# A change to a kernel

A Trainium2 kernel in raw Bass. Each change is traced through the code before it is run; then its result is given, and at the end why.

## The inputs

From the reference program:

~~~python
D_MODEL = 1024
BATCH = 1
SEQ = 256
DEPTH = 2
CONV_DIM = 512
CONV_WIDTH = 31
SB_HEADS = 8
SB_HEAD_DIM = 64
SB_DIM = SB_HEADS * SB_HEAD_DIM
SB_BLOCK = 128
GLA_HEADS = 4
GLA_DK = 128
GLA_DV = 128
GLA_KDIM = GLA_HEADS * GLA_DK
GLA_VDIM = GLA_HEADS * GLA_DV
GLA_GATE_RANK = 16
GLA_GATE_TAU = 16.0
GLA_CHUNK = 64
N_BRANCH = 3
IN_SIZES = (2 * CONV_DIM, 3 * SB_DIM, GLA_KDIM, GLA_KDIM, GLA_VDIM, GLA_VDIM, GLA_GATE_RANK, N_BRANCH * D_MODEL)
IN_COLS = 2 * CONV_DIM + 3 * SB_DIM + 2 * GLA_KDIM + 2 * GLA_VDIM + GLA_GATE_RANK + N_BRANCH * D_MODEL
D_FF = 2816
N_EXPERTS = 8
TOP_K = 2
D_FF_EXPERT = 3584
N_ADA = 6
EPS = 1e-6
kernel_name = 'hybrid_gated_conv_stickbreak_gla_moe'
_drawn_inputs = setup_inputs
def setup_inputs(seed: int = 0) -> dict:
    key = jax.random.key(seed)
    ks = iter(jax.random.split(key, 40))
    def nrm(shape, scale):
        return jax.random.normal(next(ks), shape, jnp.float32) * scale
    def gain(shape):
        return 1.0 + nrm(shape, 0.02)
    L = DEPTH
    ND = (DEPTH + 1) // 2
    NM = DEPTH // 2
    return {
        'x': nrm((BATCH, SEQ, D_MODEL), 1.0),
        'c': nrm((BATCH, D_MODEL), 1.0),
        'ada_w': nrm((L, D_MODEL, N_ADA * D_MODEL), 0.5 * D_MODEL ** -0.5),
        'ada_b': nrm((L, N_ADA * D_MODEL), 0.02),
        'mix_pre_g': gain((L, D_MODEL)),
        'mix_post_g': gain((L, D_MODEL)),
        'ffn_pre_g': gain((L, D_MODEL)),
        'ffn_post_g': gain((L, D_MODEL)),
        'w_in': nrm((L, D_MODEL, IN_COLS), D_MODEL ** -0.5),
        'gla_a2': nrm((L, GLA_GATE_RANK, GLA_KDIM), GLA_GATE_RANK ** -0.5),
        'gla_a_b': nrm((L, GLA_KDIM), 0.02),
        'conv_dw': nrm((L, CONV_WIDTH, CONV_DIM), CONV_WIDTH ** -0.5),
        'conv_dw_b': nrm((L, CONV_DIM), 0.02),
        'conv_ln_g': gain((L, CONV_DIM)),
        'conv_ln_b': nrm((L, CONV_DIM), 0.02),
        'gla_norm_g': gain((L, GLA_VDIM)),
        'w_conv_out': nrm((L, CONV_DIM, D_MODEL), CONV_DIM ** -0.5),
        'w_sb_out': nrm((L, SB_DIM, D_MODEL), SB_DIM ** -0.5),
        'w_gla_out': nrm((L, GLA_VDIM, D_MODEL), GLA_VDIM ** -0.5),
        'w_o': nrm((L, D_MODEL, D_MODEL), D_MODEL ** -0.5),
        'ffn_w_gate': nrm((ND, D_MODEL, D_FF), D_MODEL ** -0.5),
        'ffn_w_up': nrm((ND, D_MODEL, D_FF), D_MODEL ** -0.5),
        'ffn_w_down': nrm((ND, D_FF, D_MODEL), D_FF ** -0.5),
        'router_w': nrm((NM, D_MODEL, N_EXPERTS), D_MODEL ** -0.5),
        'moe_w_gate': nrm((NM, N_EXPERTS, D_MODEL, D_FF_EXPERT), D_MODEL ** -0.5),
        'moe_w_up': nrm((NM, N_EXPERTS, D_MODEL, D_FF_EXPERT), D_MODEL ** -0.5),
        'moe_w_down': nrm((NM, N_EXPERTS, D_FF_EXPERT, D_MODEL), D_FF_EXPERT ** -0.5),
    }
def setup_inputs(seed=0):
    import zlib
    import numpy as np
    out = dict(_drawn_inputs(seed))
    spreads = {}
    factors = {'mix_post_g': 2.83,
     'ffn_post_g': 4.062,
     'gla_a_b': 8.0,
     'conv_dw_b': 4.358,
     'conv_ln_g': 3.386,
     'gla_norm_g': 8.0}
    for name, (base, spread) in spreads.items():
        noise = np.random.default_rng([zlib.crc32(name.encode()), seed]).standard_normal(out[name].shape)
        drawn = base * np.exp(spread * noise) if base else spread * noise
        out[name] = __import__('jax').numpy.asarray(drawn.astype(out[name].dtype))
    for name, factor in factors.items():
        out[name] = (out[name] * factor).astype(out[name].dtype)
    return out
~~~

## The kernel

This version passes the check below. Parts that the changes do not touch are left out, as marked.

~~~python
from contextlib import ExitStack
import concourse.bass as bass
import numpy as np
# ... lines 4 to 9 stand in the diff
ACT = mybir.ActivationFunctionType
P = 128
D = 1024
T = 256
DEPTH = 2
KC = D // P
CONV = 512
TAPS = 31
SB_HEADS, SB_DH = 8, 64
GLA_HEADS, GLA_D = 4, 128
CH = 64
RANK = 16
D_FF = 2816
# ... lines 23 to 31 stand in the diff
EU = 6 * FT
Z_UNITS = 18
# ... lines 34 to 49 left out
    for layer in range(DEPTH):
# ... lines 51 to 71 left out
POS = {u: n for n, u in enumerate(PLAN)}
# ... lines 73 to 79 left out
def slots():
    slot, freed, last = {}, {}, [-1] * 4
# ... lines 82 to 92 left out
        slot[u] = min(own, key=lambda i: last[i])
# ... lines 94 to 113 left out
A_SQ = A_Y + 4 * YW
A_SK = A_SQ + 1024
A_SV = A_SK + 1024
# ... lines 117 to 120 left out
A_ST = A_GG + 1024
A_CONST = A_ST + 2048
C_ID, C_ONES, C_LNEG, C_NEG = (A_CONST + P * i for i in range(4))
C_RS = A_ST + 1536
C_RT = C_RS + T
C_MOD = A_CONST + 4 * P
# ... lines 127 to 130 left out
def program(nc, x_t, vecs, c_row, glr_w, a2, router, stream, experts, out_t):
    with ExitStack() as ctx:
        def sb(name, shape, dt=F32):
            return ctx.enter_context(nc.sbuf_tensor(name, shape, dt))
        def sem(name):
            return ctx.enter_context(nc.semaphore(name))
        raw = sb("raw", [P, RAW, WORDS])
# ... lines 138 to 147 stand in the diff
        O = bank[5:7]
        M = bank[7]
        def area(at, *dims):
            n = int(np.prod(dims))
            v = ar[:, at:at + n]
# ... lines 153 to 157 left out
        def split_area(at, *dims):
            n = int(np.prod(dims))
            if len(dims) == 1:
                return acts[:, at:at + n]
            return acts[:, at:at + n].rearrange("p (a b) -> p a b", a=dims[0])
        def f32(ap):
            return ap.bitcast(F32)
# ... lines 165 to 178 left out
        stick_e = [area(A_ST + 512 * i, 2, T) for i in range(2)]
        stick_s = [area(A_ST + 1024 + 512 * i, 2, T) for i in range(2)]
        cum, gap, e_in, e_out = area(A_SQ, 4, T), area(A_SK, 4, T), area(A_SV, 4, T), area(A_ST, 4, T)
# ... lines 182 to 184 left out
        ident, ones = area(C_ID, P), area(C_ONES, P)
# ... lines 186 to 189 left out
        def mod(layer, i):
            at = C_MOD + 80 * layer + 8 * i
            return ar[:, at:at + 8]
        SH_M, SC_M, G_M, SH_F, SC_F, G_F, A_M, P_M, A_F, P_F = range(10)
        def vec(layer, name):
# ... lines 195 to 203 stand in the diff
        prod = [area(A_SQ, 2, T), area(A_SQ + 512, 2, T)]
        def bcast(row, n):
            return row.unsqueeze(1).to_broadcast([P, n, T])
        h_tok = area(A_GATES, 2 * D)
# ... lines 208 to 220 left out
        over, place8 = area(A_GQ + 140, 8), area(A_GQ + 148, 8)
        list_f, hits = area(A_GQ + 156, 8), area(A_GQ + 164, 8)
        slot_w = area(A_GQ + 180, 1)
        router_sb = area(A_GQ + 256, KC, N_EXP)
        index = sb("index", [P, 2, 8], U32)
        xe_hi, xe_lo = split_area(0, KC * P), split_area(1024, KC * P)
        ye_hi, ye_lo = split_area(2048, D), split_area(3072, D)
        sel_t = sb("selection_turned", [P, T], F32R)
        ae_hi = [split_area(4096 + 1024 * b, 512) for b in range(2)]
        ae_lo = [split_area(4096 + 1024 * b + 512, 512) for b in range(2)]
        merged = area(A_H, KC, T)
        def flat(buffer):
            return buffer.rearrange("p a b -> p (a b)")[:, 0:384]
        SCATTER = (bank[2], bank[3], bank[7], bank[4])
        FB = Z + O
        ADA_TURN = (3, 6, 9)
        loaded = [sem(f"unit_loaded_{i}") for i in range(RAW)]
        hi_written = sem("hi_written")
# ... lines 239 to 245 left out
        mods_ready = sem("mods_ready")
        dve_step, act_step, pool_step = sem("dve_step"), sem("act_step"), sem("pool_step")
# ... lines 248 to 257 stand in the diff
        ke_ready, sc_ready, ke_copied, sc_copied = (sem("k_end_turned"), sem("gla_scores_ready"),
                                                    sem("k_end_copied"), sem("gla_scores_copied"))
# ... lines 260 to 274 left out
        conv_taps, pool_taps, scans = sem("conv_taps"), sem("pool_conv_taps"), sem("scans")
# ... lines 276 to 296 left out
        for u in W_UNITS:
            if u[0] == "out" and mixer_place(u) % 3 != 1:
                at = (5, 6) if mixer_place(u) % 3 == 0 else (3, 4)
            else:
                n = {"out": 2, "down": 0}.get(u[0], 1)
                at = [(turn_of + j) % WBANKS for j in range(n)]
# ... lines 303 to 307 left out
        def two(ap):
            return ap.rearrange("p (a b) -> p a b", a=2)
# ... lines 310 to 312 left out
        def moe_unit(step, k, rounds=0):
# ... lines 314 to 326 left out
        def _(sp):
            def load(n, value, src):
                sp.wait_ge(raw_taken, value)
                sp.dma_start(raw[:, n % RAW, :], src).then_inc(loaded[n % RAW], 16)
            sp.dma_start(ar[:, C_VEC:C_VEC + N_VEC], vecs).then_inc(vec_loaded, 16)
            sp.dma_start(cond[0], c_row.to_broadcast([P, D])).then_inc(cond_loaded, 16)
            for n in range(RAW):
                sp.dma_start(raw[:, n, :], stream[n]).then_inc(loaded[n], 16)
# ... lines 335 to 358 left out
        def _(pool):
            pool.memset(neg, -1.0).then_inc(consts, 1)
            pool.memset(ones, 1.0).then_inc(consts, 1)
            pool.memset(ar[:, C_EPS:C_EPS + 8], EPS).then_inc(consts, 1)
# ... lines 363 to 368 stand in the diff
                    w = vec(layer, "conv_dw")[:, TAPS * 3 + k:TAPS * 3 + k + 1]
                    src, acc, product = ypad[:, 3, k:k + T], conv_acc[:, 3, :], conv_tmp[:, k % 2, :]
                    if k == 0:
                        pool.tensor_scalar(acc, src, w, vec(layer, "conv_dw_b")[:, 3:4],
                                           ALU.mult, ALU.add).then_inc(pool_taps, 1)
                        continue
                    if k > 1:
                        pool.wait_ge(pool_taps, TAPS * layer + k - 1)
                    pool.tensor_scalar(product, src, w, None, ALU.mult).then_inc(pool_products, 1)
                    products[0] += 1
                    pool.wait_ge(pool_products, products[0])
                    pool.wait_ge(pool_taps, TAPS * layer + k)
                    pool.tensor_tensor(acc, acc, product, ALU.add).then_inc(pool_taps, 1)
            for layer in range(DEPTH):
                if layer:
                    pool.wait_ge(ff_split, PAIRS)
                pool.dma_start(wglr, glr_w[layer]).then_inc(lr_loaded, 16)
# ... lines 386 to 402 stand in the diff
                pool.wait_ge(pool_step, layer + 1)
                pool.memset(both[0:CH, :, CH:P], 0.0).then_inc(sc_masked, 1)
                for q in range(4):
# ... lines 406 to 409 left out
                    pool.tensor_tensor(m, m, gates[:, 2 * q:2 * q + 2, :], ALU.add).then_inc(branch_added, 1)
# ... lines 411 to 414 left out
            pool.affine_select(tril, ones, [[1, P]], ALU.is_gt, 0.0, 0, -1).then_inc(moe_consts, 1)
        @block.scalar
        def _(act):
            steps, norms = [0], [0]
            def link(ins):
                steps[0] += 1
                ins.then_inc(act_step, 1)
                act.wait_ge(act_step, steps[0])
            def write_hi(u):
                slot = POS[u] % RAW
                act.wait_ge(loaded[slot], 16 * (POS[u] // RAW + 1))
                if FREED[u]:
                    act.wait_ge(consumed, FREED[u])
                act.activation(w_hi[SLOT[u]], raw[:, slot, :], ACT.Copy).then_inc(hi_written, 1)
# ... lines 429 to 450 left out
            def merged_high(layer, half):
                for q in (2 * half, 2 * half + 1):
                    act.wait_ge(merged_pair, 4 * layer + q + 1)
                    act.activation(h_hi[:, 2 * q:2 * q + 2, :], merged[:, 2 * q:2 * q + 2, :],
                                   ACT.Copy).then_inc(merged_hi, 1)
            def copy_unit(u, to, func=ACT.Copy, scale=1.0):
                act.wait_ge(consumed, WPOS[u] + 1)
                b = BANKS[u][0][0]
                act.activation(to, two(bank[b]), func, scale=scale).then_inc(bank_read[b], 1)
# ... lines 460 to 491 left out
            def stick_ln(layer, hh):
                n = layer * SB_HEADS + hh
                e = flat(stick_e[hh % 2])
                act.wait_ge(z_ready, n + 1)
                if hh >= 2:
                    act.wait_ge(o_ready, n - 1)
                else:
                    wait_read(act, ("z", layer, 3, 0))
                link(act.activation(e, Z[hh % 2][:, 0:384], ACT.Abs))
                link(act.activation(e, e, ACT.Exp, scale=-1.0))
                act.activation(e, e, ACT.Ln, bias=1.0).then_inc(ln_ready, 1)
            def stick_att(layer, hh):
                act.wait_ge(arg_ready, layer * SB_HEADS + hh + 1)
                act.activation(flat(stick_e[hh % 2]), Z[hh % 2][:, 0:384], ACT.Exp).then_inc(att_ready, 1)
            def log_a(layer, half):
                act.wait_ge(la_ready, 2 * layer + half + 1)
                if half == 0:
                    act.wait_ge(z_ready, SB_HEADS * (layer + 1))
                for k in range(2):
                    h = 2 * half + k
                    act.activation(cum[:, h, :], M[:, T * k:T * k + T], ACT.Abs,
                                   bias=vec(layer, "gla_a_b")[:, h:h + 1]).then_inc(la_read, 1)
                    act.activation(gap[:, h, :], M[:, T * k:T * k + T], ACT.Relu,
                                   bias=neg_b[:, h:h + 1], scale=-1.0).then_inc(la_read, 1)
            def hook(layer, i):
                if i == 1:
                    if layer:
# ... lines 519 to 524 stand in the diff
                if 0 <= i - 12 < SB_HEADS:
                    stick_att(layer, i - 12)
                if 0 <= i - 11 < SB_HEADS:
# ... lines 528 to 530 left out
                if i == 21:
                    log_a(layer, 1)
                    act.wait_ge(la_read, 8 * (layer + 1))
                    link(act.activation(cum, cum, ACT.Exp, scale=-1.0))
                    act.activation(cum, cum, ACT.Ln, bias=1.0).then_inc(soft_ready, 1)
                if i == 22:
                    act.wait_ge(cum_ready, layer + 1)
                    act.wait_ge(o_ready, SB_HEADS * (layer + 1))
                    act.activation(e_in, cum, ACT.Exp, scale=-1.0 / 16).then_inc(exp_ready, 1)
                    act.activation(e_out, cum, ACT.Exp, scale=1.0 / 16).then_inc(exp_ready, 1)
                    act.activation(gap, gap, ACT.Exp, scale=-1.0 / 16).then_inc(exp_ready, 1)
                if i == 24:
                    act.wait_ge(dec_ready, layer + 1)
                    for t in range(2):
                        act.wait_ge(ke_ready, 2 * layer + t + 1)
                        act.activation(ket[:, 512 * t:512 * t + 512], Z[t][:, :], ACT.Copy).then_inc(ke_copied, 1)
                    for t in range(2):
                        act.wait_ge(sc_ready, 2 * layer + t + 1)
                        act.activation(s_t[:, 512 * t:512 * t + 512], O[t][:, :], ACT.Copy).then_inc(sc_copied, 1)
                if i == 26:
                    for t in range(2):
                        act.wait_ge(go_ready, 2 * layer + t + 1)
                        act.activation(gla_o[:, 2 * t:2 * t + 2, :], two(O[t]), ACT.Copy).then_inc(go_copied, 1)
                        act.activation(gla_sq[:, 2 * t:2 * t + 2, :], two(O[t]), ACT.Square).then_inc(go_copied, 1)
                if i == 27:
                    if layer == 0:
                        act.wait_ge(go_ready, 2)
                        act.activation(cond[1], cond[0], ACT.Copy).then_inc(cond_ready, 1)
# ... lines 559 to 562 left out
                    act.activation(rt, Z[1][:, 0:T], ACT.Copy, scale=1.0 / CONV).then_inc(mean_copied, 1)
# ... lines 564 to 585 left out
            def dense_norm():
                root_ahead()
                for q in range(4):
# ... lines 589 to 592 left out
                    act.activation(squares[:, 2 * q:2 * q + 2, :], two(FB[q]),
# ... lines 594 to 602 left out
                shift(layer, SH_F, 2 * layer + 2, split_too=(layer == 0))
            def moe_hi(step, k, rounds=0):
                slot, landed, s, w = moe_unit(step, k, rounds)
                act.wait_ge(loaded[slot], landed)
                act.wait_ge(consumed, w - SPLIT)
                act.activation(w_hi[s], raw[:, slot, :], ACT.Copy).then_inc(hi_written, 1)
            act.wait_ge(vec_loaded, 16)
            act.wait_ge(cond_loaded, 16)
            act.activation(cond[0], cond[0], ACT.Silu).then_inc(cond_ready, 1)
            act.wait_ge(consts, 5)
            act.wait_ge(x_loaded, 16)
            norm_x(0)
            for layer in range(DEPTH):
# ... lines 616 to 627 left out
                if layer == 0:
                    for i, u in enumerate(FFN_UNITS):
# ... lines 630 to 648 left out
            for q in range(4):
                act.wait_ge(htok_turned, q + 1)
                act.activation(h_tok[:, 512 * q:512 * q + 512], (O[0], O[1], M, Z[1])[q][:, :],
                               ACT.Copy).then_inc(htok_copied, 1)
# ... lines 653 to 678 left out
            def tile_high(step, odd, t):
                act.wait_ge(turned, step * FT + t + 1)
                act.activation(ae_hi[odd], bank[4][:, :], ACT.Copy).then_inc(ae_hi_done, 1)
            def input_high(step, half):
                act.wait_ge(gathered, step * 2 + half + 1)
                act.activation(xe_hi[:, 512 * half:512 * half + 512], (bank[7], bank[2])[half][:, :],
                               ACT.Copy).then_inc(xe_hi_done, 1)
# ... lines 686 to 704 left out
        def _(dve):
            steps, norms = [0], [0]
            def link(ins):
                steps[0] += 1
                ins.then_inc(dve_step, 1)
                dve.wait_ge(dve_step, steps[0])
# ... lines 711 to 715 left out
            def add_ada(u):
# ... lines 717 to 721 left out
                for j in range(2):
                    w = raw[:, n % RAW, D * j:D * j + D]
                    at = C_MOD + 80 * layer + 16 * g + 8 * j + k
                    ins = dve.scalar_tensor_tensor(w, w, 1.0, cond[layer], ALU.mult, ALU.mult,
                                                   accum_out=ar[:, at:at + 1])
                ins.then_inc(raw_taken, 1)
            def finish_mods(layer, g):
                dve.wait_ge(raw_taken, POS["ada", layer, g, KC - 1] + 1)
                at = C_MOD + 80 * layer + 16 * g
                link(dve.tensor_tensor(ar[:, at:at + 16], ar[:, at:at + 16],
                                       vec(layer, "ada_b")[:, 16 * g:16 * g + 16], ALU.add))
                if g == 0:
                    ins = dve.scalar_tensor_tensor(mod(layer, A_M), mod(layer, SC_M), 1.0,
                                                   vec(layer, "mix_pre_g"), ALU.add, ALU.mult)
                elif g == 1:
                    ins = dve.tensor_tensor(mod(layer, P_M), mod(layer, G_M), vec(layer, "mix_post_g"), ALU.mult)
                else:
                    link(dve.tensor_tensor(mod(layer, P_F), mod(layer, G_F), vec(layer, "ffn_post_g"), ALU.mult))
                    ins = dve.scalar_tensor_tensor(mod(layer, A_F), mod(layer, SC_F), 1.0,
                                                   vec(layer, "ffn_pre_g"), ALU.add, ALU.mult)
                ins.then_inc(mods_ready, 1)
                dve.wait_ge(mods_ready, 3 * layer + g + 1)
            def split(hi, lo, src, done, value):
                link(dve.tensor_copy(hi, src))
                dve.tensor_tensor(lo, src, f32(hi), ALU.subtract).then_inc(done, 1)
# ... lines 747 to 751 left out
            def norm_in(layer, a, count, split_too=True):
                if count > 1:
                    reciprocal_rms()
                for c in range(KC + 2):
                    if c < KC:
                        dve.scalar_tensor_tensor(hf[:, c, :], x[:, c, :], mod(layer, a)[:, c:c + 1], rs,
                                                 ALU.mult, ALU.mult).then_inc(h_scaled, 1)
# ... lines 759 to 762 left out
            def norm_out(src, layer, p, count, banks=None):
                reciprocal_rms()
                for c in range(KC + 1):
                    if c < KC:
                        steps[0] += 1
                        of = two(banks[c // 2])[:, c % 2, :] if banks else src[:, c, :]
                        dve.scalar_tensor_tensor(src[:, c, :], of, mod(layer, p)[:, c:c + 1], rs,
                                                 ALU.mult, ALU.mult).then_inc(dve_step, 1)
                    if c:
                        dve.wait_ge(dve_step, steps[0] - (c < KC))
                        dve.tensor_tensor(x[:, c - 1, :], x[:, c - 1, :], src[:, c - 1, :],
                                          ALU.add).then_inc(x_updated, 1)
                dve.wait_ge(x_updated, KC * count)
            def glu(layer, h):
# ... lines 777 to 781 left out
                dve.tensor_tensor(ypad[:, 2 * h:2 * h + 2, TAPS - 1:YW], two(bank[b]), sig,
                                  ALU.mult).then_inc(bank_read[b], 1)
                dve.wait_ge(bank_read[b], before + 1)
            taps_done = {}
            def taps(layer, i):
                for n in range(2):
                    for c in range(3):
                        first = (4, 4, 6)[c]
                        k = TAPS * (i - first) // (26 - first) + n
                        if i < first or k >= TAPS * (i - first + 1) // (26 - first):
                            continue
                        w = vec(layer, "conv_dw")[:, TAPS * c + k:TAPS * c + k + 1]
                        src, acc = ypad[:, c, k:k + T], conv_acc[:, c, :]
                        if k == 0:
                            ins = dve.tensor_scalar(acc, src, w, vec(layer, "conv_dw_b")[:, c:c + 1],
                                                    ALU.mult, ALU.add)
                        else:
                            dve.wait_ge(conv_taps, taps_done[c])
                            ins = dve.scalar_tensor_tensor(acc, src, w, acc, ALU.mult, ALU.add)
                        ins.then_inc(conv_taps, 1)
                        tap_count[0] += 1
                        taps_done[c] = tap_count[0]
            tap_count = [0]
            def stick_sp(layer, hh):
                n = layer * SB_HEADS + hh
                dve.wait_ge(ln_ready, n + 1)
                if hh >= 2:
                    dve.wait_ge(arg_ready, n - 1)
                dve.scalar_tensor_tensor(flat(stick_s[hh % 2]), Z[hh % 2][:, 0:384], 0.0,
                                         flat(stick_e[hh % 2]), ALU.max, ALU.add).then_inc(sp_ready, 1)
            def stick_out(layer, c):
                dve.wait_ge(o_ready, layer * SB_HEADS + 2 * c + 2)
# ... lines 814 to 828 stand in the diff
            def gla_decay(layer):
                dve.wait_ge(exp_ready, 3 * (layer + 1))
                link(dve.tensor_copy(area(C_DEC, 16), area(A_SV, 16, CH)[:, :, CH - 1]))
                link(dve.tensor_tensor(e_in, gq, e_in, ALU.mult))
                link(dve.tensor_tensor(gap, gk, gap, ALU.mult))
                dve.tensor_tensor(e_out, gk, e_out, ALU.mult).then_inc(dec_ready, 1)
            def gla_states(layer):
                for j in range(3):
                    src = (M, Z[0], Z[1])[j]
                    dve.wait_ge(ds_ready, 3 * layer + j + 1)
                    if j == 0:
                        ins = dve.tensor_copy(states[0], src[:, :])
                        link(ins)
                    else:
                        for h in range(GLA_HEADS):
                            c = P * h
                            ins = dve.scalar_tensor_tensor(states[j][:, c:c + P], states[j - 1][:, c:c + P],
                                                           decay[:, h, j:j + 1], src[:, c:c + P],
                                                           ALU.mult, ALU.add)
# ... lines 848 to 856 left out
            def merge(layer, i, u):
# ... lines 858 to 863 left out
                for j in range(2):
# ... lines 865 to 868 left out
                    dve.tensor_tensor(to, two(bank[bk]), g, ALU.mult).then_inc(bank_read[bk], 1)
                for j in range(2):
# ... lines 871 to 873 left out
                    if b == 2:
                        dve.wait_ge(branch_added, 4 * layer + q + 1)
                        m = merged[:, 2 * q:2 * q + 2, :]
                        dve.tensor_tensor(m, m, gates[:, 8 * b + 2 * q:8 * b + 2 * q + 2, :],
                                          ALU.add).then_inc(merged_pair, 1)
            def hook(layer, i):
# ... lines 880 to 908 left out
                if i == 29:
# ... lines 910 to 912 left out
                    dve.tensor_tensor(conv_acc, conv_acc, bcast(rs, 4), ALU.mult).then_inc(cv_scaled, 1)
                if i == 30:
                    dve.wait_ge(consumed, WPOS["z", layer, 27, 0] + 1)
                    dve.wait_ge(cv_silu, 4 * (layer + 1))
                    split(br_hi[0], br_lo[0], conv_tmp, a_split, layer + 1)
                if i == 32:
                    dve.wait_ge(gg_silu, layer + 1)
                    link(dve.tensor_tensor(gla_o, gla_o, gg, ALU.mult))
                    split(br_hi[2], br_lo[2], gla_o, c_split, layer + 1)
                if i in (35, 36):
                    for q in (2 * i - 70, 2 * i - 69):
                        dve.wait_ge(merged_hi, 4 * layer + q + 1)
                        dve.tensor_tensor(h_lo[:, 2 * q:2 * q + 2, :], merged[:, 2 * q:2 * q + 2, :],
                                          f32(h_hi[:, 2 * q:2 * q + 2, :]), ALU.subtract).then_inc(s_split, 1)
            def mixer_out(layer):
                for j in range(4):
                    wait_read(dve, ("wo", layer, j, 0))
                norm_out(y, layer, P_M, 2 * layer + 1)
            def moe_lo(step, k, rounds=0):
                slot, _, s, w = moe_unit(step, k, rounds)
                dve.wait_ge(hi_written, w + 1)
                dve.tensor_tensor(w_lo[s], raw[:, slot, :], f32(w_hi[s]),
                                  ALU.subtract).then_inc(raw_taken, 1)
            dve.wait_ge(cond_ready, 1)
            order = iter(PLAN)
            def take(u):
# ... lines 939 to 948 left out
            for layer in range(DEPTH):
# ... lines 950 to 968 left out
                if layer == 0:
                    for i, u in enumerate(FFN_UNITS):
# ... lines 971 to 975 left out
                        if i >= LAG and FFN_UNITS[i - LAG][0] == "up":
# ... lines 977 to 981 left out
                            dve.tensor_tensor(prod[t % 2], two(bank[bk]), silu_g[t % 2],
                                              ALU.mult).then_inc(bank_read[bk], 1)
# ... lines 984 to 994 left out
            def select(column, to, w, ready):
                for t in range(2):
                    col = bass.ds(column + 16 * t, 1)
                    dve.tensor_scalar(to[:, P * t:P * t + P], iota, places_f[:, col], w[:, col],
                                      ALU.is_equal, ALU.mult).then_inc(ready, 1)
# ... lines 1000 to 1048 left out
            def multiply(step, k, odd, t, rounds=0):
                dve.wait_ge(silu_done, step * FT + t + 1)
                dve.wait_ge(consumed, moe_unit(step, k, rounds)[3] + 1)
                dve.scalar_tensor_tensor(act_e[odd], bank[2 * odd + 1][:, :], slot_w, silu_e[odd],
                                         ALU.mult, ALU.mult).then_inc(act_done, 1)
            def split_tile(step, odd, t):
                dve.wait_ge(ae_hi_done, step * FT + t + 1)
                dve.tensor_tensor(ae_lo[odd], bank[4][:, :], f32(ae_hi[odd]), ALU.subtract).then_inc(ae_split, 1)
# ... lines 1057 to 1068 left out
            def add_result(step):
                for p in range(4):
                    dve.wait_ge(scattered, step * 4 + p + 1)
                    to = moe_y[:, 512 * p:512 * p + 512]
                    dve.tensor_tensor(to, to, SCATTER[p][:, :], ALU.add).then_inc(moe_added, 1)
# ... lines 1074 to 1107 left out
            expert_step(0, 0, first=True)
# ... lines 1109 to 1113 left out
            norm_out(area(A_GATES + 2048, KC, T), 1, P_F, 2 * DEPTH)
        @block.tensor
        def _(pe):
            norms = [0]
            pe.wait_ge(consts, 5)
            def parts(w, slot):
                return ((w_hi[slot], True), (w_hi[slot], False), (w_lo[slot], True))
            def norm_sums(first=0, last=4, squares=squares, sums=M):
                for q in range(first, last):
                    pe.wait_ge(norm_squares, 4 * norms[0] + q + 1)
                    for c in (2 * q, 2 * q + 1):
                        mm = pe.matmul(sums[:, 0:T], ones, squares[:, c, :], start=(c == 0), stop=(c == KC - 1),
                                       skip_group_check=True)
# ... lines 1127 to 1129 left out
            def keep_warm(u, count):
                wait_read(pe, u)
                for _ in range(count):
                    pe.matmul(bank[BANKS[u][0][0]][:, :], ones, area(C_ID, 4 * P), start=True, stop=True)
# ... lines 1134 to 1139 left out
            def project(u, hi, lo, ready=None, before=0, chunks=1):
                s = begin(u)
                out = two(bank[BANKS[u][0][0]])
                for k in range(KC):
                    if ready is not None:
                        pe.wait_ge(ready, before + k // chunks + 1)
                    for c in range(2):
                        for n, (w, high) in enumerate(parts(u, s)):
                            mm = pe.matmul(out[:, c, :], w[:, 256 * k + P * c:256 * k + P * c + P],
                                           (hi if high else lo)[:, k, :],
                                           start=(k == 0 and n == 0 and c == 0),
                                           stop=(k == KC - 1 and n == 2), skip_group_check=True)
                mm.then_inc(consumed, 1)
            def project_tokens(u, hi, lo):
                s = begin(u)
                out = two(bank[BANKS[u][0][0]])
                for t in range(2):
                    for k in range(KC):
                        for n, (w, high) in enumerate(parts(u, s)):
                            mm = pe.matmul(out[:, t, :], (hi if high else lo)[:, k, P * t:P * t + P],
                                           w[:, 256 * k:256 * k + 256],
                                           start=(k == 0 and n == 0), stop=(k == KC - 1 and n == 2))
                mm.then_inc(consumed, 1)
            def project_branch(u, hi, lo):
                s = begin(u)
                for c in range(4):
                    out = two(bank[BANKS[u][c // 2][0]])
                    for k in range(4):
                        for n, (w, high) in enumerate(parts(u, s)):
                            mm = pe.matmul(out[:, c % 2, :], w[:, 512 * k + P * c:512 * k + P * c + P],
                                           (hi if high else lo)[:, k, :],
                                           start=(k == 0 and n == 0), stop=(k == 3 and n == 2))
                mm.then_inc(consumed, 1)
            def project_down(u):
                t = u[2]
                pe.wait_ge(ff_split, t + 1)
                s = begin(u)
                for f in range(2):
                    for c in range(KC):
                        out = two(FB[c // 2])
                        for n, (w, high) in enumerate(parts(u, s)):
                            first = t == 0 and f == 0 and n == 0 and c % 2 == 0
                            last = t == PAIRS - 1 and f == 1 and n == 2
                            mm = pe.matmul(out[:, c % 2, :], w[:, 1024 * f + P * c:1024 * f + P * c + P],
                                           (ff_hi if high else ff_lo)[t % 2][:, f, :],
                                           start=first, stop=last, skip_group_check=True)
# ... lines 1186 to 1191 stand in the diff
                    pe.wait_ge(att_ready, n - 1)
# ... lines 1193 to 1202 stand in the diff
                          skip_group_check=True).then_inc(arg_ready, 1)
            def stick_o(layer, hh):
# ... lines 1205 to 1211 stand in the diff
                          skip_group_check=True)
                pe.matmul(out[:, P:T], sv[:, 1, 64 * hh:64 * hh + 64], e[:, T:T + P], start=False, stop=True,
                          skip_group_check=True).then_inc(o_ready, 1)
# ... lines 1215 to 1253 left out
            def gla_out(layer):
                pe.wait_ge(st_ready, layer + 1)
                pe.wait_ge(sc_masked, layer + 1)
                for h in range(GLA_HEADS):
                    out = two(O[h // 2])[:, h % 2, :]
                    for t in range(2):
                        pe.matmul(out[:, P * t:P * t + P], gv[:, t, P * h:P * h + P],
                                  s_t[:, 512 * t + P * h:512 * t + P * h + P], start=(t == 0), stop=False,
                                  skip_group_check=True)
                    for j in range(1, 4):
                        mm = pe.matmul(out[:, CH * j:CH * j + CH], states[j - 1][:, P * h:P * h + P],
                                       e_in[:, h, CH * j:CH * j + CH], start=False, stop=(j == 3),
                                       skip_group_check=True)
# ... lines 1267 to 1273 left out
            def conv_sums(layer, src, ready, value, done):
                pe.wait_ge(ready, value)
                pe.wait_ge(pool_taps, TAPS * (layer + 1))
# ... lines 1277 to 1354 left out
            for q in range(4):
                t, half = divmod(q, 2)
                for c in range(4):
                    mm = pe.transpose((O[0], O[1], M, Z[1])[q][:, P * c:P * c + P],
# ... lines 1359 to 1361 left out
            pe.matmul(Z[0][:, 16:24], tril, pick_f[:, 0:8], start=True, stop=True)
            pe.matmul(Z[0][:, 24:32], ones, pick_f[:, 0:8], start=True, stop=False)
            pe.matmul(Z[0][:, 24:32], tril, pick_f[:, 8:16], start=False, stop=True)
            pe.matmul(Z[0][:, 32:40], ones, pick_f[:, 0:8], start=True, stop=False)
            pe.matmul(Z[0][:, 32:40], ones, pick_f[:, 8:16], start=False, stop=True).then_inc(counted, 1)
# ... lines 1367 to 1370 left out
                return s
            def gate_up(step, k, b, half, rounds=0):
                s = moe_begin(step, k, rounds)
                for kk in range(4):
                    c = P * (4 * half + kk)
                    for n, (w, high) in enumerate(parts(None, s)):
                        mm = pe.matmul(bank[b][:, :], (xe_hi if high else xe_lo)[:, c:c + P],
                                       w[:, 512 * kk:512 * kk + 512],
                                       start=(half == 0 and kk == 0 and n == 0),
                                       stop=(half == 1 and kk == 3 and n == 2))
                mm.then_inc(consumed, 1)
            def down(step, k, odd, half, t, first=False, last=False, rounds=0):
                if half == 0:
                    pe.wait_ge(ae_split, step * FT + t + 1)
                s = moe_begin(step, k, rounds)
                for f in range(2):
                    c = P * (2 * half + f)
                    for d in range(2):
                        for n, (w, high) in enumerate(parts(None, s)):
                            mm = pe.matmul(bank[5 + d][:, :], (ae_hi if high else ae_lo)[odd][:, c:c + P],
                                           w[:, 1024 * f + 512 * d:1024 * f + 512 * d + 512],
                                           start=(first and half == 0 and f == 0 and n == 0),
                                           stop=(last and half == 1 and f == 1 and n == 2),
                                           skip_group_check=True)
                mm.then_inc(consumed, 1)
            def turn(step, odd, t):
                pe.wait_ge(act_done, step * FT + t + 1)
                for c in range(4):
                    mm = pe.transpose(bank[4][:, P * c:P * c + P], act_e[odd][:, P * c:P * c + P], ident)
                mm.then_inc(turned, 1)
            def gather(step, half):
                if half == 0:
                    pe.wait_ge(sel_ready, step * 2 + 2)
                for c in range(4):
                    for t in range(2):
                        at = D * t + P * (4 * half + c)
                        mm = pe.matmul((bank[7], bank[2])[half][:, P * c:P * c + P],
                                       h_tok[:, at:at + P], sel[:, P * t:P * t + P],
# ... lines 1409 to 1444 left out
            def tile(step, r, rounds, t, first):
# ... lines 1446 to 1453 stand in the diff
                down(step, k + 5, 1 - odd, 1, t - 1, rounds=rounds)
                turn(step, odd, t)
# ... lines 1456 to 1462 left out
def lay_out(inputs):
# ... lines 1464 to 1467 left out
    for layer in range(DEPTH):
        for name in VECS:
            if name == "conv_dw":
                w = f[name][layer].reshape(TAPS, 4, P)
                vecs.append(w.transpose(2, 1, 0).reshape(P, 4 * TAPS))
# ... lines 1473 to 1479 left out
    for n, (kind, layer, a, b) in enumerate(PLAN):
# ... lines 1481 to 1536 left out
~~~

## The check

Each version is built for the chip and then run in the instruction-level simulator with its race detector on. The run must end, and the outputs must be finite and agree with the reference within bounds. A version can fail by a data race, a semaphore race, a deadlock, NaN or inf, wrong values, a read of memory that it has not written, or a refusal by the build. The simulator fills memory that was never written with NaN and refuses most reads of bytes that still belong to an earlier tile.

## Change 1, to the kernel above

~~~diff
--- before.py
+++ after.py
@@ -4,6 +4,7 @@
 from concourse import mybir
 F32 = mybir.dt.float32
 F32R = mybir.dt.float32r
+BF16 = mybir.dt.bfloat16
 I32 = mybir.dt.int32
 U32 = mybir.dt.uint32
 ALU = mybir.AluOpType
@@ -23,9 +24,11 @@
 N_EXP = 8
 D_FFE = 3584
 EPS = 1e-6
+FAR = -2.0 ** 100
 WORDS = 2048
 RAW = 6
 SPLIT = 2
+SHIFT = 16
 LAG = 2
 WBANKS = 3
 FT = D_FFE // 512
@@ -138,10 +141,11 @@
         w_hi2 = sb("w_hi", [P, SPLIT, WORDS], F32R)
         w_lo2 = sb("w_lo", [P, SPLIT, WORDS], F32R)
         ar = sb("arena", [P, A_END])
-        acts = sb("acts", [P, 10240], F32R)
-        w_hi = [w_hi2[:, 0, :], w_hi2[:, 1, :], acts[:, 4096:6144], acts[:, 6144:8192]]
-        w_lo = [w_lo2[:, 0, :], w_lo2[:, 1, :], acts[:, 8192:10240], acts[:, 8192:10240]]
+        acts = sb("acts", [P, 10240 + SHIFT], F32R)
+        w_hi = [w_hi2[:, 0, :], w_hi2[:, 1, :], acts[:, SHIFT + 4096:SHIFT + 6144], acts[:, 6144:8192]]
+        w_lo = [w_lo2[:, 0, :], w_lo2[:, 1, :], acts[:, SHIFT + 8192:SHIFT + 10240], acts[:, 8192:10240]]
         ints = sb("ints", [P, 24], I32)
+        one_or_zero, far_or_zero = sb("one_or_zero", [P, P], BF16), sb("far_or_zero", [P, P], BF16)
         bank = [ctx.enter_context(nc.psum_tensor(f"bank{i}", [P, 512], F32)) for i in range(8)]
         WB = bank[0:3]
         Z = bank[3:5]
@@ -195,9 +199,9 @@
             at, n = VECS[name]
             at += C_VEC + V_LAYER * layer
             return ar[:, at:at + n]
-        h_hi, h_lo = split_area(0, KC, T), split_area(2048, KC, T)
-        br_hi = [split_area(4096 + 2048 * b, 4, T) for b in range(3)]
-        br_lo = [split_area(4096 + 2048 * b + 1024, 4, T) for b in range(3)]
+        h_hi, h_lo = split_area(SHIFT, KC, T), split_area(SHIFT + 2048, KC, T)
+        br_hi = [split_area(SHIFT + 4096 + 2048 * b, 4, T) for b in range(3)]
+        br_lo = [split_area(SHIFT + 4096 + 2048 * b + 1024, 4, T) for b in range(3)]
         ff_hi = [split_area(4096 + 1024 * b, 2, T) for b in range(2)]
         ff_lo = [split_area(4096 + 1024 * b + 512, 2, T) for b in range(2)]
         silu_g = [area(A_Y, 2, T), area(A_Y + 512, 2, T)]
@@ -248,10 +252,9 @@
         norm_squares, norm_sum, norm_root = sem("norm_squares"), sem("norm_sum"), sem("norm_root")
         h_scaled, h_ready, h_split = sem("h_scaled"), sem("h_ready"), sem("h_split")
         lr_ready, lr_copied = sem("low_rank_ready"), sem("low_rank_copied")
-        z_ready, ln_ready, sp_ready, sp_masked = (sem("stick_z_ready"), sem("stick_ln_ready"),
-                                                  sem("stick_sp_ready"), sem("stick_sp_masked"))
-        arg_ready, att_ready, att_masked, o_ready = (sem("stick_arg_ready"), sem("stick_att_ready"),
-                                                     sem("stick_att_masked"), sem("stick_o_ready"))
+        z_ready, ln_ready, sp_ready = sem("stick_z_ready"), sem("stick_ln_ready"), sem("stick_sp_ready")
+        arg_ready, att_ready, o_ready = sem("stick_arg_ready"), sem("stick_att_ready"), sem("stick_o_ready")
+        mask_written = sem("mask_written")
         o_split = sem("stick_o_split")
         la_ready, la_read, soft_ready = sem("log_a_ready"), sem("log_a_read"), sem("softplus_ready")
         cum_ready, exp_ready, dec_ready = sem("cumulated"), sem("exponentials_ready"), sem("decayed_ready")
@@ -363,6 +366,11 @@
             pool.wait_ge(consts, 3)
             pool.affine_select(l_neg, neg, [[-1, P]], ALU.is_ge, 0.0, 0, 1).then_inc(consts, 1)
             pool.affine_select(ident, ones, [[-1, P]], ALU.is_equal, 0.0, 0, 1).then_inc(consts, 1)
+            pool.memset(far_or_zero[:, :], 0.0).then_inc(mask_written, 1)
+            pool.wait_ge(mask_written, 1)
+            pool.affine_select(far_or_zero[:, :], far_or_zero[:, :], [[1, P]], ALU.is_gt, FAR, 0,
+                               -1).then_inc(mask_written, 1)
+            pool.affine_select(one_or_zero[:, :], ones, [[-1, P]], ALU.is_equal, 0.0, 0, 1).then_inc(mask_written, 1)
             products = [0]
             def taps(layer, k0, k1):
                 for k in range(k0, k1):
@@ -386,17 +394,7 @@
                 pool.dma_start(a2_sb[0:RANK, :], a2[layer]).then_inc(lr_loaded, 16)
                 pool.memset(ypad[:, :, 0:TAPS - 1], 0.0).then_inc(pad_zeroed, 1)
                 wait_read(pool, ("z", layer, 3, 0))
-                taps(layer, 0, 20)
-                for i in range(SB_HEADS + 1):
-                    if i < SB_HEADS:
-                        s = stick_s[i % 2][:, :, 0:P]
-                        pool.wait_ge(sp_ready, layer * SB_HEADS + i + 1)
-                        pool.affine_select(s, s, [[0, 2], [1, P]], ALU.is_gt, 0.0, 0, -1).then_inc(sp_masked, 1)
-                    if i:
-                        e = stick_e[(i - 1) % 2][:, :, 0:P]
-                        pool.wait_ge(att_ready, layer * SB_HEADS + i)
-                        pool.affine_select(e, e, [[0, 2], [1, P]], ALU.is_gt, 0.0, 0, -1).then_inc(att_masked, 1)
-                taps(layer, 20, TAPS)
+                taps(layer, 0, TAPS)
                 pool.wait_ge(sc_copied, 2 * (layer + 1))
                 both = area(A_GQ, 8, P)
                 pool.affine_select(both, both, [[0, 8], [1, P]], ALU.is_ge, 0.0, 0, -1).then_inc(pool_step, 1)
@@ -519,6 +517,8 @@
                         norm_x(2 * layer)
                     shift(layer, SH_M, 2 * layer + 1)
                     act.activation(neg_b, vec(layer, "gla_a_b"), ACT.Copy, scale=-1.0).then_inc(lr_copied, 1)
+                if i == 6:
+                    act.preload_act_table_set("natural_log_exp_and_others")
                 if i == 2:
                     act.wait_ge(lr_ready, layer + 1)
                     act.activation(glr[0:RANK, :], M[0:RANK, 0:T], ACT.Copy).then_inc(lr_copied, 1)
@@ -814,15 +814,12 @@
                 split(br_hi[1][:, c, :], br_lo[1][:, c, :], O[c % 2][:, 0:T], o_split, 4 * layer + c + 1)
             def gla_cum(layer):
                 dve.wait_ge(soft_ready, layer + 1)
-                link(dve.tensor_tensor(cum, cum, gap, ALU.add))
                 for h in range(GLA_HEADS):
                     for c in range(4):
-                        s = cum[:, h, CH * c:CH * c + CH]
-                        ins = dve.tensor_tensor_scan(gap[:, h, CH * c:CH * c + CH], ones[:, 0:CH], s, 0.0,
-                                                     ALU.mult, ALU.add)
-                        ins.then_inc(scans, 1)
+                        at = slice(CH * c, CH * c + CH)
+                        dve.tensor_tensor_scan(cum[:, h, at], cum[:, h, at], gap[:, h, at], 0.0,
+                                               ALU.add, ALU.add).then_inc(scans, 1)
                 dve.wait_ge(scans, 16 * (layer + 1))
-                link(dve.tensor_copy(cum, gap))
                 c4 = area(A_SQ, 16, CH)
                 dve.tensor_tensor(area(A_SK, 16, CH), c4[:, :, CH - 1:CH].to_broadcast([P, 16, CH]), c4,
                                   ALU.subtract).then_inc(cum_ready, 1)
@@ -1186,6 +1183,8 @@
                         if t == PAIRS - 1 and f == 1 and c in (1, 3, 5):
                             mm.then_inc(down_done, 1)
                 mm.then_inc(consumed, 1)
+            def bcast16(row):
+                return row.unsqueeze(1).to_broadcast([P, 2, P])
             def stick_z(layer, hh):
                 n, c, p = layer * SB_HEADS + hh, hh // 2, 64 * (hh % 2)
                 if hh >= 2:
@@ -1193,10 +1192,14 @@
                 q, k = sq[p:p + 64, c, :], sk[p:p + 64, c, :]
                 pe.matmul(Z[hh % 2][:, 0:T], k[:, 0:P], q, start=True, stop=False, skip_group_check=True)
                 pe.matmul(Z[hh % 2][:, T:T + P], k[:, P:T], q[:, P:T], start=False, stop=False,
-                          skip_group_check=True).then_inc(z_ready, 1)
+                          skip_group_check=True)
+                if n == 0:
+                    pe.wait_ge(mask_written, 3)
+                pe.matmul(two(Z[hh % 2])[:, :, 0:P], one_or_zero[:, :], bcast16(far_or_zero[:, :]), start=False,
+                          stop=False, skip_group_check=True).then_inc(z_ready, 1)
             def stick_sum(layer, hh):
                 z, s = Z[hh % 2], flat(stick_s[hh % 2])
-                pe.wait_ge(sp_masked, layer * SB_HEADS + hh + 1)
+                pe.wait_ge(sp_ready, layer * SB_HEADS + hh + 1)
                 pe.matmul(z[:, 0:T], l_neg, s[:, 0:T], start=False, stop=False, skip_group_check=True)
                 pe.matmul(z[:, P:T], neg, s[:, T:T + P], start=False, stop=False, skip_group_check=True)
                 pe.matmul(z[:, T:T + P], l_neg, s[:, T:T + P], start=False, stop=True,
@@ -1205,7 +1208,7 @@
                 n, c, p = layer * SB_HEADS + hh, hh // 2, 64 * (hh % 2)
                 if c >= 2 and hh % 2 == 0:
                     pe.wait_ge(o_split, 4 * layer + c - 1)
-                pe.wait_ge(att_masked, n + 1)
+                pe.wait_ge(att_ready, n + 1)
                 e = flat(stick_e[hh % 2])
                 out = O[c % 2][p:p + 64, :]
                 pe.matmul(out[:, 0:T], sv[:, 0, 64 * hh:64 * hh + 64], e[:, 0:T], start=True, stop=False,
@@ -1446,8 +1449,8 @@
                 k, odd = 4 + 6 * r, 1 - r
                 for j in range(2):
                     gate_up(step, k + j, 2 * odd, j, rounds)
-                if first:
-                    turn(step, 0, 0)
+                    if first and j == 0:
+                        turn(step, 0, 0)
                 for j in range(2):
                     gate_up(step, k + 2 + j, 2 * odd + 1, j, rounds)
                 down(step, k + 4, 1 - odd, 0, t - 1, first=first, rounds=rounds)
~~~

### Trace

1. Inventory.
- Names: `BF16`, `FAR = -2^100`, `SHIFT = 16`.
- `acts` grows to 10256 columns. `w_hi[2]`, `w_lo[2]`, `h_hi`, `h_lo`, `br_hi` and `br_lo` move up by 16. `w_hi[3]`, `w_lo[3]`, `ff_hi`, `ff_lo`, `xe_*`, `ye_*` and `ae_*` do not move.
- New bf16 tiles `one_or_zero` and `far_or_zero`, [128,128] each.
- Semaphores `sp_masked` and `att_masked` go; `mask_written` comes. Pool builds the two tiles.
- Pool loses its masking loop, and `taps(layer, 0, TAPS)` runs unbroken.
- ScalarE gets a table preload at `i == 6`.
- `gla_cum` scans in place over `cum` and `gap`.
- `stick_z` gets a third matmul into Z; `stick_sum` and `stick_o` wait on `sp_ready` and `att_ready`.
- The first `turn` in `tile` moves between the two first `gate_up` calls.

2. Mask tiles. Are they written before they are read? Pool does the memset of `far_or_zero` (count 1), waits for 1, selects in place (2), then builds `one_or_zero` (3). The source `ones` is covered by `pool.wait_ge(consts, 3)`. PE waits `mask_written` 3 at n == 0, before its first read. The three increments total exactly 3, so the wait means all of them.
The keep condition is j - p > 0. `far_or_zero[p, j]` is 0 where the query is after the key and FAR elsewhere, the same triangle as the removed selects. -2^100 is a power of two, exact in bf16.

3. Mask matmul. The output is `two(Z)[:, :, 0:P]`, columns 0:128 and 256:384, the two diagonal blocks that the old `[:, :, 0:P]` select covered. The moving operand is [128, 2, 128] with a zero step, 256 columns in all, within 512. The first matmul's `start=True` clears the bank's bits and writes 0:256. The second writes 256:384 onto clear bits. The third finds all its bits set and adds. `z_ready` sits on the last matmul, and matmuls complete in program order.
Does the K=64 matmul beside a K=128 one break the row-tile warning? The Trainium skill's PSUM page reports a collision for different row tiles of one tiling mode. This pair is a half-height tile and the full array sharing rows, and the page does not measure that pair. It stays a small open risk.

4. Values. In a masked place Abs gives about 1.27e30, Exp of its negative gives 0, and Ln(1) gives 0. `max(z,0) + 0` is 0, so the softplus contribution is 0 as before. The argument stays near -2^100, so its Exp is 0. Nothing becomes inf; elsewhere zeros are added.

5. Removed waits. `stick_sp` writes `stick_s` and increments `sp_ready`; PE now waits for hh+1 of it. `stick_att` writes `stick_e`, and PE waits `att_ready` n+1. Reuse at hh >= 2 stays guarded by `o_ready` n-1 and `arg_ready` n-1. Pool no longer touches either buffer, so no unguarded accessor remains. Its later `sc_copied` wait stands alone before the select on `A_GQ`.

6. `gla_cum`. The scan gives state = (cum[t] + state) + gap[t], the running sum of the old cum + gap. `cum` now holds the result directly, so the dropped copy is not needed. ScalarE finished `gap` before `soft_ready`, through `la_read` 8(layer+1). All 16 scans are waited for before `gap` (at `A_SK`) is overwritten by the subtraction. This is sound.

7. `turn`. With `first`, PE runs `gate_up` j=0, then waits `act_done` for tile 0, then runs j=1. Bank 4 is not the `gate_up` bank `2 * odd`. Can DVE be stuck before `multiply` of tile 0? That needs a later unit's `moe_lo` ahead of it, whose `moe_hi` waits `consumed` at w - SPLIT. The interleaving on DVE is left out, so this is undecided. Unit k+2 would only need unit k, which has been consumed.

8. Columns of `acts`, written out:
- h_hi 16..2064, h_lo 2064..4112.
- br 0: 4112..6160; br 1: 6160..8208; br 2: 8208..10256.
- w_hi[2] 4112..6160, w_lo[2] 8208..10256; these align with br 0 and br 2.
- w_hi[3] 6144..8192, w_lo[3] 8192..10240.
- ff_hi[0] 4096..4608, ff_lo[0] 4608..5120; ff_hi[1] 5120..5632, ff_lo[1] 5632..6144.
The top end is 10256, which is the new size, so nothing goes out of bounds. Two new overlaps appear: w_hi[2] with w_hi[3] at 6144..6160, and h_lo with ff_hi[0] at 4096..4112. Before the change h_lo ended at 4096, exactly where ff_hi[0] began.

9. The first overlap. Slots 2 and 3 already shared their whole w_lo region, so they cannot be live together. The 16 columns may still matter at the hand-over from br_lo[0] to slot 3, but `FREED` is left out. No claim.

10. The second overlap. Is h_lo live while ff_hi[0] is written? In layer 0 the dense FFN normalises with `shift(layer, SH_F, 2 * layer + 2, split_too=(layer == 0))`, which splits the hidden state for this layer's projections. `project` reads `lo[:, k, :]` for k = 0..7. Chunk 7 of h_lo is 2064 + 1792 = 3856..4112, so tokens 240..255 of chunk 7 lie in 4096..4112.
D_FF = 2816 gives 11 pairs of 256 columns, each with a gate and an up unit. All of them need the normalised input again. `project_down` waits `ff_split` t+1 and reads `ff_hi[t % 2]`, so ff_hi[0] is written for t = 0, 2, 4, ..., 10.

11. Run the trips. t=0: gate 0 and up 0 are projected, DVE forms `prod[0]`, and ff_hi[0] is written. Its columns 0..15 (f=0, tokens 0..15) replace h_lo chunk 7, tokens 240..255. The pair-1 gate and up projections then read those bytes with the high weights. t=2 writes them again while later gate units remain; only after t=10 do no readers remain.
Is there an order? The producer waits for its own up unit through `consumed`. The double buffer, `LAG` 2 and the printed `i >= LAG and FFN_UNITS[i - LAG][0] == "up"` show DVE handling an up result two units late, while PE goes on with later units. Any wait protecting ff_hi[0] concerns the old down unit t-2, not h_lo readers. So the write of ff_hi[0] and PE's read of h_lo[:, 7, :] in a following unit have no order between them. Even in a lucky order the values are wrong: a residue of order 2^-12 is replaced by a product of ordinary size. The exact writer is in left-out lines, but the addresses follow from the printed views.

12. Other pieces. The table preload adds no memory access. `xe`, `ye` and `ae` belong to the expert phase, where h_lo is not split again.

13. Weighing. The mask, scan and semaphore changes hold on the page. The certain fault is the partial shift: h_lo runs 16 columns into ff_hi[0] during the dense FFN. An unordered write against PE reads is met first by the race detector; wrong values would be the second form. The `turn` move and the slot-3 hand-over rank lower. The forecast is a data race.

Verdict before the run: it fails with a data race (chance of passing: 4 in 100).

### Result

The version failed with a data race.

~~~text
RaceCondition: Single-core race (core 0)
WRITE(acts) without proper synchronization with prior op READ(acts) which is PE instruction #2223, but this WRITE is only synchronized with PE instructions through #2179.
Prior Instruction I-7003 :  PE Matmult out=[dt.float32@bank1_set:[[512, 128], [1, 256]]] in=[dt.float32r@acts_set+3856:[[10256, 128], [1, 256]], dt.float32r@w_hi_set+3840:[[4096, 128], [1, 128]]] start_tensor_calc=False stop_tensor_calc=False tile_size=(128, 128) tile_position=(0, 0) 
Current Instruction I-2845 : DVE TensorCopy wait:S[bank_read_0]>=14 out=[dt.float32r@acts_set+4096:[[10256, 128], [1, 512]]] in=[dt.float32@arena_set+11384:[[21744, 128], [1, 512]]]  update:S[dve_step]++1
~~~

## Trying a fix

Steps 10 and 11 found it: the DVE copy writes `ff_hi[0]` at `acts` 4096..4608, PE #2223 reads `h_lo` chunk 7 at 3856..4112, and the write is ordered only through #2179. Moving `ff_*` alone would enter unmoved slot 3 at 6144, so both must move by `SHIFT`.

~~~diff
--- before.py
+++ after.py
@@ -143,6 +143,8 @@
         ar = sb("arena", [P, A_END])
         acts = sb("acts", [P, 10240 + SHIFT], F32R)
-        w_hi = [w_hi2[:, 0, :], w_hi2[:, 1, :], acts[:, SHIFT + 4096:SHIFT + 6144], acts[:, 6144:8192]]
-        w_lo = [w_lo2[:, 0, :], w_lo2[:, 1, :], acts[:, SHIFT + 8192:SHIFT + 10240], acts[:, 8192:10240]]
+        w_hi = [w_hi2[:, 0, :], w_hi2[:, 1, :], acts[:, SHIFT + 4096:SHIFT + 6144],
+                acts[:, SHIFT + 6144:SHIFT + 8192]]
+        w_lo = [w_lo2[:, 0, :], w_lo2[:, 1, :], acts[:, SHIFT + 8192:SHIFT + 10240],
+                acts[:, SHIFT + 8192:SHIFT + 10240]]
         ints = sb("ints", [P, 24], I32)
         one_or_zero, far_or_zero = sb("one_or_zero", [P, P], BF16), sb("far_or_zero", [P, P], BF16)
@@ -203,6 +205,6 @@
         br_hi = [split_area(SHIFT + 4096 + 2048 * b, 4, T) for b in range(3)]
         br_lo = [split_area(SHIFT + 4096 + 2048 * b + 1024, 4, T) for b in range(3)]
-        ff_hi = [split_area(4096 + 1024 * b, 2, T) for b in range(2)]
-        ff_lo = [split_area(4096 + 1024 * b + 512, 2, T) for b in range(2)]
+        ff_hi = [split_area(SHIFT + 4096 + 1024 * b, 2, T) for b in range(2)]
+        ff_lo = [split_area(SHIFT + 4096 + 1024 * b + 512, 2, T) for b in range(2)]
         silu_g = [area(A_Y, 2, T), area(A_Y + 512, 2, T)]
         prod = [area(A_SQ, 2, T), area(A_SQ + 512, 2, T)]
~~~

`h_lo` ends at 4112, where `ff_hi[0]` now starts; `ff_lo[1]` ends at 6160, where `w_hi[3]` starts, and `w_lo[3]` ends at 10256, the size of `acts`. The old disjointness returns. The expert views stay put, and `ae_lo[1]` ends at 6144, below slot 3. The chief remaining risks are the moved `turn`, whose DVE order is partly unprinted, and expert writes over the tail of `h_lo`, which is likely read long before. Chance of passing: 84 in 100.

The patched version passed the check.

The pass confirms that shifting `ff_*` and slot 3 cures the fault; no part of the change is given up, and nothing ran on a chip. The try's "both must move" is too strong: `h_hi` and `h_lo` back at 0 and 2048 would also part this pair. "The old disjointness returns" is false for the expert views: `h_hi` still meets `ye_hi` at 2048 to 2064, and `h_lo` meets `ae_hi[0]`; that those reads come earlier was a guess.

## Why change 1 failed

The rule, from the message and the code, is that accesses by two engines to overlapping bytes need an ordering when at least one of them is a write. In the passing kernel no printed wait protected this pair; the addresses did, since `h_lo` ended at 4096.

A chip would be harmed as well: engines are ordered only by semaphores, and even when this read comes first, later gate and up units would multiply by FFN data.

The trace in hindsight. Steps 10 and 11 decided it, with the exact columns and the two engines.

Step 8 is false where it says "Two new overlaps appear". There are also `br_lo[0]` (5136 to 6160) with `w_hi[3]` at 6144 to 6160, `br_lo[1]` (7184 to 8208) with `w_lo[3]` at 8192 to 8208, `h_hi` with `ye_hi` at 2048 to 2064, and `h_lo` with `ae_hi[0]` at 4096 to 4112, so at least six.

Step 11's account of the producer's waits rested on left-out lines, and its "order 2^-12" was a guess.

Step 7 is off by one where it says that unit k+2 would need unit k. The printed `act.wait_ge(consumed, w - SPLIT)` asks for a count of w - 2, while `multiply` asks for w + 1 to know that the unit at place w is consumed. If the places are consecutive, unit k+2 needs only the units before k; `moe_unit` is left out.

The slot-3 hand-over of step 9 was never judged; the patched version moves slot 3 and so restores its old place beside the mixer views. That version keeps the mask matmul, the scan, the removed waits and the moved `turn` as change 1 wrote them, and it passed with all of them together, so the deadlock left undecided in step 7 did not occur. The row-tile doubt of step 3 stays open for a chip.

To carry over. When a change shifts some views of a shared buffer and leaves others, write out start and end columns of every view and compare each shifted range with each unshifted range. Where two newly overlap and one is written, check whether both can be live at once and what orders their accesses.
